# A change to a kernel

A Trainium2 kernel in raw Bass. Each change is traced through the code before it is run; then its result is given, and at the end why.

## The inputs

From the reference program:

~~~python
D_MODEL = 1024
BATCH = 1
SEQ = 256
DEPTH = 2
HEAD_DIM = 64
N_MIXERS = 4
GROUP_WIDTH = D_MODEL // N_MIXERS
N_HEADS = GROUP_WIDTH // HEAD_DIM
ROPE_THETA = 10000.0
EPS = 1e-6
Q_BLOCK = 128
NEG_INF = -1e30
NSA_CMP_LEN = 32
NSA_CMP_STRIDE = 16
NSA_SLC_LEN = 64
NSA_TOP_N = 16
NSA_WINDOW = 512
NSA_FORCED_LOCAL = 2
DIFF_HALF = HEAD_DIM // 2
MLSTM_CHUNK = 64
MLSTM_CONV = 4
DILATED_PATTERNS = ((128, 1), (512, 4), (2048, 16))
DILATED_PAD = 2048
D_FF = ((8 * D_MODEL + 3 * 256 - 1) // (3 * 256)) * 256
IN_SPLITS = (
    GROUP_WIDTH,
    HEAD_DIM, HEAD_DIM,
    HEAD_DIM, HEAD_DIM,
    HEAD_DIM, HEAD_DIM,
    3 * N_HEADS,
    GROUP_WIDTH, GROUP_WIDTH, GROUP_WIDTH,
    GROUP_WIDTH, GROUP_WIDTH,
    N_HEADS, N_HEADS, GROUP_WIDTH,
    GROUP_WIDTH, GROUP_WIDTH, GROUP_WIDTH,
)
D_IN = sum(IN_SPLITS)
DEPTH_2 = 4
N_MIXERS_2 = 3
N_RET = len(range(0, DEPTH_2, N_MIXERS_2))
N_CF = len(range(1, DEPTH_2, N_MIXERS_2))
RET_HEADS = 4
RET_CHUNK = 128
def setup_inputs(seed=0):
    out = dict(first_inputs(seed))
    for name, value in second_inputs(seed + 1).items():
        if name != "x":
            out[name + "_2"] = value
    return out
def setup_inputs(seed=0):
    import zlib
    import numpy as np
    out = dict(_drawn_inputs(seed))
    spreads = {}
    factors = {'mlstm_norm': 2.957,
     'cf_b_pw1_2': 6.452,
     'cf_b_dw_2': 3.1,
     'cf_ln_b_2': 7.535,
     'cf_b_pw2_2': 4.303}
    for name, (base, spread) in spreads.items():
        noise = np.random.default_rng([zlib.crc32(name.encode()), seed]).standard_normal(out[name].shape)
        drawn = base * np.exp(spread * noise) if base else spread * noise
        out[name] = jnp.asarray(drawn.astype(out[name].dtype))
    for name, factor in factors.items():
        out[name] = (out[name] * factor).astype(out[name].dtype)
    return out
~~~

## The kernel

This version passes the check below. Parts that the changes do not touch are left out, as marked.

~~~python
import math
from contextlib import ExitStack
import numpy as np
import concourse.bass as bass
from concourse import mybir
from concourse.alu_op_type import AluOpType as ALU
F32 = mybir.dt.float32
FR = mybir.dt.float32r
I32 = mybir.dt.int32
ACT = mybir.ActivationFunctionType
AX = mybir.AxisListType
P = 128
S = 256
DM = 1024
DIN = 2964
FF1 = 2816
FF2 = 4096
EPS = 1e-6
LN_EPS = 1e-5
NEG = -1e30
# ... lines 21 to 27 stand in the diff
C_BQ, C_BK, C_BV, C_CU, C_CV, C_CI, C_CO = 652, 908, 1164, 1420, 1676, 1932, 1940
C_DQ, C_DK, C_DV = 2196, 2452, 2708
T_AQ, T_KC, T_VC, T_KS, T_KW, T_AR, T_BQ, T_BK, T_DQ, T_DK, T_MQ, T_MK = 0, 2, 3, 4, 5, 6, 8, 10, 12, 14, 12, 14
V_L = 314
V_NM, V_NF, V_CW, V_CB, V_PK, V_PV, V_WQ, V_WK = 0, 8, 16, 24, 26, 42, 58, 186
V_NG = 2 * V_L
V_GN = V_NG + 64
V_B1 = V_GN + 32
V_DW = V_B1 + 16
V_BD = V_DW + 248
V_LG = V_BD + 8
V_LB = V_LG + 8
# ... lines 40 to 63 left out
    def put(at, a):
        a = np.asarray(a, np.float32).reshape(2, P, -1)
        k[:, at:at + 2 * a.shape[2]] = a.transpose(1, 0, 2).reshape(P, -1)
# ... lines 67 to 97 left out
class Queue:
    def __init__(self, sem):
        self.sem, self.count, self.ops = sem, 0, []
    def __call__(self, fn, *after, inc=True):
        if inc:
            self.count += 1
        self.ops.append((fn, after, self.sem if inc else None, 1))
        return (self.sem, self.count)
    def dma(self, fn, sem, value, *after):
        self.ops.append((fn, after, sem, 16))
        return (sem, value)
    def issue(self, eng):
        seen = {}
        for fn, after, sem, n in self.ops:
# ... lines 112 to 120 left out
            if sem is not None:
# ... lines 122 to 125 left out
    def get(self):
        return self.idle.pop(0)
    def put(self, i, *tokens):
        self.idle.append((i, tokens))
def build(nc, A):
    ctx = ExitStack()
    with ctx:
        def sb(name, shape, dt=F32, c=ctx):
            return c.enter_context(nc.sbuf_tensor(name, shape, dt))
        sem = lambda name: ctx.enter_context(nc.semaphore(name))
        s_pe, s_act, s_dve, s_pool = sem("s_pe"), sem("s_act"), sem("s_dve"), sem("s_pool")
# ... lines 137 to 140 left out
        PE, SA, DV, PO, SP = Queue(s_pe), Queue(s_act), Queue(s_dve), Queue(s_pool), Queue(None)
# ... lines 142 to 144 left out
        X = sb("X", [P, 2, DM])
        AH = sb("AH", [P, 8, S], FR)
        AL = sb("AL", [P, 8, S], FR)
        VT = sb("VT", [P, 8, S])
        XS = sb("XS", [P, 2, DM])
        VEC = sb("VEC", [P, NV])
# ... lines 151 to 158 stand in the diff
        G = AR[:, 0:2 * DM].rearrange("p (a n) -> p a n", a=2)
        st_at = [0]
# ... lines 161 to 167 stand in the diff
        rD, rW, rH = Ring(3), Ring(2), Ring(2)
        ID = KC[:, K_ID:K_ID + P]
# ... lines 170 to 180 left out
        def bc(ap, axis, n):
            a = ap.unsqueeze(axis)
            shape = list(a.shape)
            shape[axis] = n
            return a.to_broadcast(shape)
        t_x = SP.dma(lambda e: e.dma_start(X[:, :, :], A["x"].rearrange("(t p) d -> p t d", p=P)), s_x, 16)
        t_vec = SP.dma(lambda e: e.dma_start(VEC[:, :], A["vec"]), s_vec, 16)
        t_const = SP.dma(lambda e: e.dma_start(KC[:, :], A["const"][:, 0:K_DM]), s_const, 16)
        t_row = SP.dma(lambda e: e.dma_start(ROW[:, :], A["row"][0:1, 0:2 * R_L].to_broadcast([P, 2 * R_L])), s_row, 16)
        t_ones = PO(lambda e: e.memset(ONES[:, :], 1.0))
        t_mh = PO(lambda e: e.memset(MH[:, :], -0.5))
# ... lines 192 to 212 left out
        for i in range(4):
# ... lines 214 to 226 left out
            else:
                for col in (1024, 2048, 0, 1536, 2560, 512):
                    matrix(A["sc_w_in"][0], col, 512, DM)
                for nb in range(2):
                    matrix(A["sc_w_out"][0], nb * 512, 512, DM)
            for b in range(9):
# ... lines 233 to 238 stand in the diff
        hl_free = {}
        ready = {}
        state = {"load": 0, "conv": 0, "use": 0}
# ... lines 242 to 259 left out
        def convert_next():
            c = state["conv"]
            if c >= len(chunks):
                return
            state["conv"] += 1
            src, kt, n = chunks[c]
            if isinstance(src, list):
                hl_free[c] = hl_free.get(c - NHL, ())
                return
            r, h, m = raw[c % NRAW], c % NHL, kt * n
            loaded = loaded_at[c]
            free = hl_free.get(c - NHL, ())
            th = SA(lambda e: e.activation(wh[h][:, 0:m], r[:, 0:m], ACT.Copy), loaded, *free)
            tl = DV(lambda e: e.tensor_tensor(wl[h][:, 0:m], r[:, 0:m], wh[h][:, 0:m].bitcast(F32), ALU.subtract), loaded, th, *free)
            raw_free[c] = (th, tl)
            ready[c] = (th, tl)
            while state["load"] < len(chunks) and state["load"] - NRAW in raw_free:
                load_next()
        for _ in range(NRAW):
            load_next()
        for _ in range(2):
            convert_next()
        def use():
            if isinstance(chunks[state["use"]][0], list):
                state["use"] += 1
                convert_next()
            c = state["use"]
            state["use"] += 1
            _, kt, n = chunks[c]
            view = lambda t: t[c % NHL][:, 0:kt * n].rearrange("p (k n) -> p k n", k=kt)
            return c, kt, n, view(wh), view(wl), ready[c]
        def rows_times(acth, actl, nk, after, seed=None):
            for out in rows_steps(acth, actl, nk, after, seed):
                pass
            return out
        def rows_steps(acth, actl, nk, after, seed=None):
            slot, free = rD.get()
            ps = psD[slot]
            k0 = 0
            if seed is not None:
# ... lines 300 to 322 stand in the diff
                c, kt, n, H_, L_, got = use()
                for k in range(kt):
                    kk = k0 + k
                    for f in range(n // P):
                        o = ps[:, f // 2, (f % 2) * S:(f % 2) * S + S]
                        h, lo = H_[:, k, f * P:(f + 1) * P], L_[:, k, f * P:(f + 1) * P]
                        a, b = acth[:, kk, :], actl[:, kk, :]
                        first = kk == 0 and f % 2 == 0
                        w = tuple(got) + tuple(free) + tuple(after(kk))
                        PE(lambda e, o=o, w_=h, m=a, s_=first: e.matmul(o, w_, m, start=s_, stop=False, skip_group_check=True), *w, inc=False)
                        PE(lambda e, o=o, w_=h, m=b: e.matmul(o, w_, m, start=False, stop=False, skip_group_check=True), inc=False)
                        last = k == kt - 1 and f == n // P - 1
                        tok = PE(lambda e, o=o, w_=lo, m=a, z=kk == nk - 1: e.matmul(o, w_, m, start=False, stop=z, skip_group_check=True), inc=last)
# ... lines 336 to 342 stand in the diff
            w = tuple(got) + tuple(after)
            for k in range(kt):
# ... lines 345 to 352 left out
        def open_rows():
            (a, fa), (b, fb) = rD.get(), rD.get()
# ... lines 355 to 360 stand in the diff
            rH.put(x, tok)
        def get_wide():
            if rD.idle:
# ... lines 364 to 376 left out
        def split(hi, lo, src, *after):
            th = SA(lambda e: e.activation(hi, src, ACT.Copy), *after)
            tl = DV(lambda e: e.tensor_tensor(lo, src, hi.bitcast(F32), ALU.subtract), th, *after)
            return th, tl
        def rstd_of(ss, n, scale, eps, *after):
            ms, r = stat(n), stat(n)
            t = DV(lambda e: e.tensor_scalar(ms, ss, scale, eps, ALU.mult, ALU.add), *after)
            return r, PO(lambda e: e.tensor_tensor(r, ms, MH[:, 0:n], ALU.pow), t, t_mh)
# ... lines 385 to 400 left out
        vt_free = [[(), ()], [(), ()]]
        xs_free = [(), ()]
        def vt_wait():
            return tuple(x for y in vt_free for z in y for x in z)
        def vt_set(*tokens):
            for t in range(2):
# ... lines 407 to 451 stand in the diff
        prev_pe = ()
        def first_layer(l, xr, prev_pe):
# ... lines 454 to 456 left out
            Z = asb([P, 2, DIN])
            FT = asb([P, 16, S])
            CU = asb([P, 2, S + 4])
# ... lines 460 to 462 left out
            GBT = asb([P, H, S])
            BLK = [GBT[:, 2 * i:2 * i + 2, :].rearrange("p a (b n) -> p (a b) n", b=8) for i in range(2)]
            KB = Z[:, 0, C_CU:C_CU + S].rearrange("p (j n) -> p j n", j=2)
# ... lines 466 to 472 stand in the diff
            DNL = asb([P, 64])
            LM = UC[:, 0, 0:64]
            TM = UC[:, 0, :]
# ... lines 476 to 482 left out
            vt_in = vt_wait()
# ... lines 484 to 486 left out
            o_done = [[], []]
            k = {}
            def z_stream():
# ... lines 490 to 496 stand in the diff
                    rD.put(slot, ta, td)
                    k["z", col] = (ta, td)
                act_free[0] = (tok,)
# ... lines 500 to 523 left out
            def rope(a, dim, cc, sn, ns, *after):
                nh = a.shape[2]
                hf = dim // 2
                tmp = VF[:, 0:2 * nh * dim].rearrange("p (t h d) -> p t h d", t=2, h=nh)
# ... lines 528 to 534 stand in the diff
                k["rope"] = t_
                return t_
            def heads(col, nh, dim):
# ... lines 538 to 583 left out
            def softmax(t, q, kx, scale, bias, count, after):
# ... lines 585 to 600 left out
                if count is not None:
                    c_ = bc(KC[:, count + t * S:count + t * S + n], 1, H)
                    t4 = DV(lambda e: e.tensor_tensor(e_, e_, c_, ALU.mult), t3)
# ... lines 604 to 609 left out
            def values(col):
                return lambda kt, h: Z[:, kt, col + (h // 2) * P:col + (h // 2) * P + P]
# ... lines 612 to 619 stand in the diff
            lv = ROW[:, rb + R_LAM:rb + R_LAM + 128].rearrange("p (a c d) -> p a c d", a=2, c=2)
# ... lines 621 to 625 left out
            t_lam = DV(lambda e: e.scalar_tensor_tensor(lam, le[:, 0:1], lam_init, le[:, 1:2], ALU.add, ALU.subtract), t1)
# ... lines 627 to 656 left out
            def gates_prep():
# ... lines 658 to 677 left out
                t_f = DV(lambda e: e.tensor_copy(sg[:, 4], psW[w][:, 0:8].rearrange("p (t g) -> p t g", t=2)), tok)
                rW.put(w, t_f)
# ... lines 680 to 689 stand in the diff
                    tok = (tok,)
# ... lines 691 to 787 left out
                            t_c = DV(lambda e, w=w, q=q: e.tensor_copy(CS[0:32, 0, q * 64:(q + 1) * 64], psW[w][0:32, 0:64]), tok, k["qk"])
# ... lines 789 to 841 left out
                    k["oa", t] = DV(lambda e, t=t, a3=a3, cf=cf: e.tensor_tensor(osl(t, 0), a3, bc(cf, 2, 64), ALU.mult), tok, t1, *ofree)
                    rW.put(w, k["oa", t])
            def shared_keys(t, gi, ktile, vcol):
# ... lines 845 to 847 left out
                tz = DV(lambda e: e.tensor_tensor(in_order(cf), in_order(rz), by_pair(gate[:, t, 4 * gi + 4:4 * gi + 8]), ALU.mult), tz, k["gate"])
                yield from until(("oa", t), "qk")
                w, av, tok, rds = yield from weighted(t, e_, te, lambda kt, h: Z[:, kt, vcol:vcol + P])
# ... lines 851 to 860 stand in the diff
                for c in range(2):
                    sub = lambda tile: (lambda h: FT[(h % 2) * 64 + c * 32:(h % 2) * 64 + c * 32 + 32, tile + h // 2, :])
                    x, e_, te, rz, tz = yield from softmax(t, sub(T_BQ), sub(T_BK), 32.0 ** -0.5, K_CB, None, (k["b"],))
                    if c == 1:
                        tz = DV(lambda e, rz=rz: e.tensor_scalar(rz, rz, lam, None, ALU.mult), tz, t_lam)
                    w, av, tok, rds = yield from weighted(t, e_, te, values(C_BV))
                    rE.put(x, *rds)
# ... lines 868 to 877 stand in the diff
            def dilated(t):
                yield from until("d")
                x, e_, te, rz, tz = yield from softmax(t, lambda h: half(T_DQ, h), lambda h: half(T_DK, h), 0.125, K_DB, K_DC, (k["d"],))
# ... lines 881 to 891 left out
            together(z_stream(), tasks, WIDTH)
# ... lines 893 to 902 stand in the diff
            blocks, g_ready = [], {}
            first_free = vt_wait()
            nblk = -(-FF1 // 512)
# ... lines 906 to 917 stand in the diff
                    blocks.append(hidden(g4, nf, t1))
                    g_ready[b] = blocks[b][2]
                    act_free[0] = (tok,)
                if b:
# ... lines 922 to 933 stand in the diff
        for l in range(2):
            xr, prev_pe = first_layer(l, xr, prev_pe)
        gcount = [0, 0]
        def gains(G, i, src, *after):
            gcount[i] += 1
            return SP.dma(lambda e: e.dma_start(G[:, i, :], src.to_broadcast([P, DM])), s_g[i], 16 * gcount[i], *after)
# ... lines 940 to 971 stand in the diff
            kind, j = i % 3, i // 3
            def load_gains(*after):
                return gains(G, 0, A["norm_g"][i, 1:2, :], *g_free[0], *after), gains(G, 1, A["norm_g"][i, 3:4, :], *g_free[1], *after)
# ... lines 975 to 978 left out
            if kind == 0:
# ... lines 980 to 997 left out
                for dst, turn in ((SI, 0.0), (CO, 0.25)):
# ... lines 999 to 1007 left out
                    t1 = SA(lambda e, dst=dst: e.activation(dst[:, :], rr, ACT.Sin), t1)
                t_cs = t1
# ... lines 1010 to 1016 stand in the diff
                    t2 = DV(lambda e, p4=p4, b4=b4, SI=SI: e.tensor_tensor(b4, p4, bc(SI[:, :], 1, 4), ALU.mult), tok)
                    put_wide(slot, t2)
                    D = (QT if nb < 2 else KT)[:, (nb % 2) * 4:(nb % 2) * 4 + 4, :]
# ... lines 1020 to 1023 left out
                for h in range(H):
                    for s_ in range(2):
# ... lines 1026 to 1030 left out
                        m = slice(0, 256) if s_ == 0 else slice(256, 384)
                        t_pt = DV(lambda e, w=w, h=h, n=n, m=m, PT=PT, DMK=DMK: e.tensor_tensor(PT[:, h, m], psW[w][:, 0:n], DMK[:, h, m], ALU.mult), tok, t_dm)
# ... lines 1033 to 1039 stand in the diff
                t_v = (ta, t_v)
                acc, accfree = open_rows()
# ... lines 1042 to 1048 stand in the diff
                    for t in range(2):
                        w, free = rW.get()
# ... lines 1051 to 1064 left out
                def transposed_head(h):
# ... lines 1066 to 1068 left out
                    for t in range(2):
# ... lines 1070 to 1074 left out
                        tv.append(DV(lambda e, w=w, t=t, g=g: e.tensor_tensor(v4[:, :, t * P:(t + 1) * P], psW[w].rearrange("p (i n) -> p i n", i=4), g, ALU.mult), tp, *wait))
# ... lines 1076 to 1089 left out
            elif kind == 1:
                msb([P, 2, DM])
                HP = msb([P, 8, S + 30])
                HC = msb([P, 8, S])
# ... lines 1094 to 1146 stand in the diff
                    seeds[0] += 1
                    for t in range(2):
                        PE(lambda e, t=t, nb=nb: e.matmul(ps[:, t, :], ONES[0:1, :], B2[:, nb * 512:(nb + 1) * 512], start=True, stop=False), t_b2, *free, inc=False)
            else:
                msb([P, 2, DM])
                U = msb([P, 8, S + 2])
                CV = msb([P, 8, S])
                t_z = PO(lambda e, U=U: e.memset(U[:, :, 0:2], 0.0), *base)
                cr = {}
# ... lines 1156 to 1162 stand in the diff
                    ta = SA(lambda e, v4=v4, p4=p4: e.activation(v4, p4, ACT.Copy), tok, *vfree)
                    put_wide(slot, ta)
# ... lines 1165 to 1179 left out
                for b in range(2):
                    v4, t1 = cr[b]
# ... lines 1182 to 1188 stand in the diff
                for nb in range(2):
                    slot, ps, tok, _ = rows_times(xh, xl, nk, m_after, seed)
# ... lines 1191 to 1194 left out
            act_ready = norm_to_act(xr, V_NG + 16 * i + 8)
            acc, accfree = open_rows()
# ... lines 1197 to 1203 stand in the diff
                    t1 = SA(lambda e, r4=r4, p4=p4: e.activation(r4, p4, ACT.Relu), tok, *(first_free if b < 2 else blocks[b - 2][2]))
                    put_wide(slot, t1)
# ... lines 1206 to 1222 left out
        SP.ops.append((lambda e: e.wait_ge(s_out, 32), (), None, 0))
# ... lines 1224 to 1282 left out
~~~

## The check

Each version is built for the chip and then run in the instruction-level simulator with its race detector on. The run must end, and the outputs must be finite and agree with the reference within bounds. A version can fail by a data race, a semaphore race, a deadlock, NaN or inf, wrong values, a read of memory that it has not written, or a refusal by the build. The simulator fills memory that was never written with NaN and refuses most reads of bytes that still belong to an earlier tile.

## Change 1, to the kernel above

~~~diff
--- before.py
+++ after.py
@@ -21,7 +21,7 @@
 H = 4
 NRAW = 4
 NHL = 3
-WIDTH = 4
+WIDTH = 6
 CH = 2048
 ZB = ((1420, 512), (1932, 264), (0, 512), (512, 396), (908, 512), (2196, 512), (2708, 256))
 C_AQ, C_KC, C_VC, C_KS, C_VS, C_KW, C_VW, C_AG = 0, 256, 320, 384, 448, 512, 576, 640
@@ -151,8 +151,9 @@
         KC = sb("KC", [P, K_DM])
         ROW = sb("ROW", [P, 2 * R_L])
         ONES = sb("ONES", [P, P])
-        MH = sb("MH", [P, S])
-        ST = sb("ST", [P, 896])
+        MH = sb("MH", [P, 8])
+        DG = sb("DG", [P, 2, P])
+        ST = sb("ST", [P, 888])
         HH = [sb(f"HH{i}", [P, 4, S], FR) for i in range(2)]
         HL = [sb(f"HL{i}", [P, 4, S], FR) for i in range(2)]
         AR = sb("AR", [P, 16384])
@@ -161,7 +162,7 @@
         def stat(n):
             a = st_at[0]
             st_at[0] += n
-            assert st_at[0] <= 896
+            assert st_at[0] <= 888
             return ST[:, a:a + n]
         psD = [ctx.enter_context(nc.psum_tensor(f"psD{i}", [P, 2, 512], F32)) for i in range(4)]
         psW = [psD[3][:, i, :] for i in range(2)]
@@ -233,6 +234,7 @@
                 if b < 8:
                     matrix(A["mlp_w1"][i], b * 512, 512, DM)
                 rows(A["mlp_w2"][i], (b - 1) * 512, 512)
+        by_t = {}
         raw_free = {}
         raw_count = [0] * NRAW
         loaded_at = {}
@@ -300,23 +302,30 @@
                 seed(ps, free)
             while k0 < nk:
                 c, kt, n, H_, L_, got = use()
-                for k in range(kt):
-                    kk = k0 + k
-                    for t in range(2):
+                toks = []
+                for t in range(2):
+                    for k in range(kt):
+                        kk = k0 + k
                         o = ps[:, t, 0:n]
                         a = acth[:, kk, t * P:(t + 1) * P]
                         b = actl[:, kk, t * P:(t + 1) * P]
                         first = kk == 0 and seed is None
-                        w = tuple(got) + tuple(free) + tuple(after(kk))
+                        w = tuple(got) + tuple(free) + tuple(after(kk, t))
                         PE(lambda e, o=o, a=a, m=H_[:, k, :], f=first: e.matmul(o, a, m, start=f, stop=False), *w, inc=False)
                         PE(lambda e, o=o, a=a, m=L_[:, k, :]: e.matmul(o, a, m, start=False, stop=False), inc=False)
                         last = k == kt - 1
                         tok = PE(lambda e, o=o, a=b, m=H_[:, k, :], z=kk == nk - 1: e.matmul(o, a, m, start=False, stop=z), inc=last)
+                    toks.append(tok)
+                by_t[slot] = toks
                 hl_free[c] = (tok,)
                 k0 += kt
                 convert_next()
                 yield slot, ps, tok, n
         def cols_times(acth, actl, nk, after):
+            for out in cols_steps(acth, actl, nk, after):
+                pass
+            return out
+        def cols_steps(acth, actl, nk, after):
             slot, ps, free = get_wide()
             k0 = 0
             while k0 < nk:
@@ -336,7 +345,7 @@
                 hl_free[c] = (tok,)
                 k0 += kt
                 convert_next()
-            return slot, ps, tok, n // P
+                yield slot, ps, tok, n // P
         def rows_part(ps, hh, hl, kt, first, last, *after):
             c, kt_, n, H_, L_, got = use()
             assert kt_ == kt
@@ -355,6 +364,24 @@
             return [(a, psD[a]), (b, psD[b])], (fa, fb)
         def add_rows(acc, free, blk, first, last):
             x, kt, got = blk
+            if last:
+                two = [use(), use()]
+                for t in range(2):
+                    for nb in range(2):
+                        c, _, n, H_, L_, ready_ = two[nb]
+                        ps = acc[nb][1]
+                        for k in range(kt):
+                            o, a, b = ps[:, t, 0:n], HH[x][:, k, t * P:(t + 1) * P], HL[x][:, k, t * P:(t + 1) * P]
+                            PE(lambda e, o=o, a=a, m=H_[:, k, :]: e.matmul(o, a, m, start=False, stop=False), *ready_, *got, inc=False)
+                            PE(lambda e, o=o, a=a, m=L_[:, k, :]: e.matmul(o, a, m, start=False, stop=False), inc=False)
+                            tok = PE(lambda e, o=o, a=b, m=H_[:, k, :], z=k == kt - 1: e.matmul(o, a, m, start=False, stop=z), inc=k == kt - 1)
+                        by_t[acc[nb][0]] = (by_t[acc[nb][0]][0], tok) if t else (tok,)
+                        hl_free[c] = (tok,)
+                        acc[nb] = acc[nb][:2] + (tok,)
+                convert_next()
+                convert_next()
+                rH.put(x, tok)
+                return
             for nb in range(2):
                 tok = rows_part(acc[nb][1], HH[x], HL[x], kt, first, last, *got, *free[nb])
                 acc[nb] = acc[nb][:2] + (tok,)
@@ -407,45 +434,58 @@
                 for j in range(2):
                     vt_free[t][j] = tokens
         act_free = [()]
-        def transposed(src, t, gain, after, reads):
-            out = []
+        def of(ready_):
+            return lambda kk, t=None: [x for u in ((0, 1) if t is None else (t,)) for x in ready_[u][kk // 4]]
+        def transposed(src, t, gain, after, scale=None):
+            tv, vs, reads = [], [], []
             for j in range(2):
                 w, free = rW.get()
                 for i in range(4):
-                    tp = PE(lambda e, w=w, i=i, j=j: e.transpose(psW[w][:, i * P:(i + 1) * P], src[:, t, (4 * j + i) * P:(4 * j + i + 1) * P], ID),
-                            *after, *free, t_const, inc=i == 3)
+                    a = src[:, t, (4 * j + i) * P:(4 * j + i + 1) * P]
+                    if scale is None:
+                        tp = PE(lambda e, w=w, i=i, a=a: e.transpose(psW[w][:, i * P:(i + 1) * P], a, ID), *after, *free, t_const, inc=i == 3)
+                    else:
+                        tp = PE(lambda e, w=w, i=i, a=a: e.matmul(psW[w][:, i * P:(i + 1) * P], a, scale, start=True, stop=True), *after, *free, inc=i == 3)
                 v = VT[:, 4 * j:4 * j + 4, t * P:(t + 1) * P]
                 p3 = psW[w].rearrange("p (i n) -> p i n", i=4)
                 if gain is None:
-                    tv = DV(lambda e, v=v, p3=p3: e.tensor_copy(v, p3), tp, *vt_free[t][j])
+                    tv.append(DV(lambda e, v=v, p3=p3: e.tensor_copy(v, p3), tp, *vt_free[t][j]))
                 else:
                     g = bc(VEC[:, gain + 4 * j:gain + 4 * j + 4], 2, P)
-                    tv = DV(lambda e, v=v, p3=p3, g=g: e.tensor_tensor(v, p3, g, ALU.mult), tp, t_vec, *vt_free[t][j])
-                rW.put(w, tv)
-                th, tl = split(AH[:, 4 * j:4 * j + 4, t * P:(t + 1) * P], AL[:, 4 * j:4 * j + 4, t * P:(t + 1) * P], v, tv, *act_free[0])
-                vt_free[t][j] = (th, tl)
-                out += [th, tl]
+                    tv.append(DV(lambda e, v=v, p3=p3, g=g: e.tensor_tensor(v, p3, g, ALU.mult), tp, t_vec, *vt_free[t][j]))
+                rW.put(w, tv[j])
+                vs.append(v)
                 reads.append(tp)
-            return out
+            for j in range(2):
+                vt_free[t][j] = split(AH[:, 4 * j:4 * j + 4, t * P:(t + 1) * P], AL[:, 4 * j:4 * j + 4, t * P:(t + 1) * P], vs[j], tv[j], *act_free[0])
+            return list(vt_free[t]), tuple(reads)
+        def rstd_of_halves(ss, t0, t1):
+            part, ms, r = stat(1), stat(1), stat(1)
+            t0 = DV(lambda e: e.tensor_scalar(part, ss[:, 0:1], 1.0 / DM, EPS, ALU.mult, ALU.add), t0)
+            t1 = DV(lambda e: e.scalar_tensor_tensor(ms, ss[:, 1:2], 1.0 / DM, part, ALU.mult, ALU.add), t1, t0)
+            return r, PO(lambda e: e.tensor_tensor(r, ms, MH[:, 0:1], ALU.pow), t1, t_mh)
+        dg_free = [(), ()]
         def norm_to_act(x_ready, gain):
             ready_ = []
             for t in range(2):
-                ss = stat(1)
-                ta = SA(lambda e, t=t, ss=ss: e.activation(XS[:, t, :], X[:, t, :], ACT.Square, accum_out=ss), *x_ready[t], *xs_free[t])
-                r, tr = rstd_of(ss, 1, 1.0 / DM, EPS, ta)
-                ts = DV(lambda e, t=t, r=r: e.tensor_scalar(XS[:, t, :], X[:, t, :], r, None, ALU.mult), tr, ta, *x_ready[t])
-                reads = []
-                ready_ += transposed(XS, t, gain, [ts], reads)
-                xs_free[t] = tuple(reads)
+                ss, ts = stat(2), []
+                for nb in range(2):
+                    cut = slice(nb * 512, (nb + 1) * 512)
+                    ts.append(SA(lambda e, t=t, cut=cut, ss=ss, nb=nb: e.activation(XS[:, t, cut], X[:, t, cut], ACT.Square, accum_out=ss[:, nb:nb + 1]), x_ready[t][nb], *xs_free[t]))
+                xs_free[t] = tuple(ts)
+                r, tr = rstd_of_halves(ss, *ts)
+                td = DV(lambda e, t=t, r=r: e.tensor_scalar(DG[:, t, :], ID, r, None, ALU.mult), tr, t_const, *dg_free[t])
+                got, dg_free[t] = transposed(X, t, gain, (td, *x_ready[t]), DG[:, t, :])
+                ready_.append(got)
             return ready_
-        xr = [(t_x,), (t_x,)]
+        xr = [(t_x, t_x), (t_x, t_x)]
         def residual(nb_list, nk, acth, actl, after):
             toks = [[], []]
             for nb in range(2):
                 slot, ps, tok, n = rows_times(acth, actl, nk, after)
                 for t in range(2):
                     xs = X[:, t, nb * 512:(nb + 1) * 512]
-                    tx = DV(lambda e, xs=xs, ps=ps, t=t: e.tensor_tensor(xs, ps[:, t, :], xs, ALU.add), tok, *xr[t])
+                    tx = DV(lambda e, xs=xs, ps=ps, t=t: e.tensor_tensor(xs, ps[:, t, :], xs, ALU.add), by_t[slot][t], xr[t][nb])
                     toks[t].append(tx)
                 rD.put(slot, tx)
             return [tuple(toks[0]), tuple(toks[1])], tok
@@ -466,7 +506,7 @@
             VB = Z[:, 1, C_CU:C_CU + S]
             VF = VT[:, :, :].rearrange("p a b -> p (a b)")
             KR = VF[:, 1536:2048].rearrange("p (i t n) -> p i t n", i=2, t=2)
-            DG = VF[:, 1024:1536].rearrange("p (h n) -> p h n", h=H)
+            DQ = VF[:, 1024:1536].rearrange("p (h n) -> p h n", h=H)
             CS = UC[:, 1, :].rearrange("p (t n) -> p t n", t=2)
             PC = CU[:, 0, 0:P]
             SG = asb([P, 64])
@@ -490,7 +530,7 @@
                 for col, n in ZB:
                     while not rD.idle:
                         yield
-                    for slot, ps, tok, n in rows_steps(AH, AL, 8, lambda kk: act_ready):
+                    for slot, ps, tok, n in rows_steps(AH, AL, 8, of(act_ready)):
                         yield
                     ta = SA(lambda e, ps=ps, col=col, n=n: e.activation(Z[:, 0, col:col + n], ps[:, 0, 0:n], ACT.Copy), tok)
                     td = DV(lambda e, ps=ps, col=col, n=n: e.tensor_copy(Z[:, 1, col:col + n], ps[:, 1, 0:n]), tok)
@@ -528,7 +568,7 @@
                 c_ = bc(KC[:, cc:cc + 2 * dim].rearrange("p (t d) -> p t d", t=2), 2, nh)
                 s_ = bc(KC[:, sn:sn + dim].rearrange("p (t d) -> p t d", t=2), 2, nh)
                 n_ = bc(KC[:, ns:ns + dim].rearrange("p (t d) -> p t d", t=2), 2, nh)
-                DV(lambda e: e.tensor_tensor(tmp[:, :, :, 0:hf], a[:, :, :, hf:dim], n_, ALU.mult), *after, *vt_in, t_const)
+                DV(lambda e: e.tensor_tensor(tmp[:, :, :, 0:hf], a[:, :, :, hf:dim], n_, ALU.mult), *after, *vt_in, t_const, *([k["rope"]] if "rope" in k else []))
                 t_ = DV(lambda e: e.tensor_tensor(tmp[:, :, :, hf:dim], a[:, :, :, 0:hf], s_, ALU.mult))
                 t_ = DV(lambda e: e.tensor_tensor(a, a, c_, ALU.mult), t_)
                 t_ = DV(lambda e: e.tensor_tensor(a, a, tmp, ALU.add), t_)
@@ -612,8 +652,8 @@
             def head_norm(t, g, after):
                 o3 = osl(t, g)
                 ss = stat(4)
-                t_ = DV(lambda e: e.tensor_tensor(tm3, o3, o3, ALU.mult), after, k["qk"])
-                t_ = DV(lambda e: e.tensor_reduce(ss, tm3, AX.X, ALU.add), t_)
+                t_ = DV(lambda e: e.tensor_tensor(tm3, o3, o3, ALU.mult), after, k["qk"], k.get("tm", k["qk"]))
+                k["tm"] = t_ = DV(lambda e: e.tensor_reduce(ss, tm3, AX.X, ALU.add), t_)
                 r, t_ = rstd_of(ss, 4, 1.0 / 64, EPS, t_)
                 yield
                 return o3, DV(lambda e: e.tensor_tensor(o3, o3, bc(r, 2, 64), ALU.mult), t_)
@@ -680,10 +720,10 @@
                 t_gg = DV(lambda e: e.tensor_tensor(sg[:, 5], Z[:, :, C_CI:C_CI + 4], sg[:, 4], ALU.subtract), t_f)
                 tok = ()
                 for s_ in range(2):
-                    t1 = DV(lambda e, s_=s_: e.tensor_tensor(DG.rearrange("p (i j) n -> p i j n", i=2), bc(bc(ID, 1, 2), 1, 2), bc(by_pair(sg[:, 5, s_, :]), 3, P), ALU.mult), t_gg, *vt_in, t_const, *tok)
+                    t1 = DV(lambda e, s_=s_: e.tensor_tensor(DQ.rearrange("p (i j) n -> p i j n", i=2), bc(bc(ID, 1, 2), 1, 2), bc(by_pair(sg[:, 5, s_, :]), 3, P), ALU.mult), t_gg, *vt_in, t_const, *tok)
                     yield
                     w2, free = yield from slot_of(rW)
-                    tok = PE(lambda e, w2=w2: e.matmul(psW[w2], ONES[:, :], DG, start=True, stop=True), t1, *free)
+                    tok = PE(lambda e, w2=w2: e.matmul(psW[w2], ONES[:, :], DQ, start=True, stop=True), t1, *free)
                     t_gb = SA(lambda e, w2=w2, s_=s_: e.activation(GBT[:, :, s_ * P:(s_ + 1) * P], psW[w2].rearrange("p (h n) -> p h n", h=H), ACT.Copy), tok)
                     rW.put(w2, t_gb)
                     vt_out.append(tok)
@@ -851,10 +891,10 @@
                 rE.put(x, *rds)
                 yield
                 pv = av[:, :, 0:64] if gi == 0 else av[:, :, 64:128]
-                t1 = DV(lambda e: e.tensor_tensor(tm3, pv, bc(cf, 2, 64), ALU.mult), tok, tz, k["qk"])
+                t1 = DV(lambda e: e.tensor_tensor(tm3, pv, bc(cf, 2, 64), ALU.mult), tok, tz, k["qk"], k.get("tm", k["qk"]))
                 rW.put(w, t1)
                 t1 = DV(lambda e: e.tensor_tensor(opair(t), opair(t), tm3.rearrange("p (i j) d -> p i j d", i=2), ALU.add), t1, k["oa", t])
-                k["oa", t] = t1
+                k["oa", t] = k["tm"] = t1
                 o_done[t].append(t1)
             def differential(t):
                 yield from until("b", "qk")
@@ -868,10 +908,10 @@
                     yield
                     for pv, hs, pl in parts(av):
                         dst = osl(t, 1, hs) if c == 0 else tm3[:, hs, :]
-                        t1 = DV(lambda e, dst=dst, pv=pv, pl=pl, rz=rz: e.tensor_tensor(dst, pv, bc(rz[:, pl], 2, 64), ALU.mult), tok, tz, *ofree, k["qk"])
+                        t1 = DV(lambda e, dst=dst, pv=pv, pl=pl, rz=rz: e.tensor_tensor(dst, pv, bc(rz[:, pl], 2, 64), ALU.mult), tok, tz, *ofree, k["qk"], k.get("tm", k["qk"]))
                     rW.put(w, t1)
                 o3 = osl(t, 1)
-                t1 = DV(lambda e: e.tensor_tensor(o3, o3, tm3, ALU.subtract), t1)
+                k["tm"] = t1 = DV(lambda e: e.tensor_tensor(o3, o3, tm3, ALU.subtract), t1)
                 o3, t1 = yield from head_norm(t, 1, t1)
                 t1 = DV(lambda e: e.tensor_tensor(o3, o3, bc(DNL[:, :], 1, H), ALU.mult), t1, t_dn)
                 o_done[t].append(t1)
@@ -893,10 +933,9 @@
             vt_set(k["rope"], *vt_out)
             act_ready = []
             for t in range(2):
-                reads = []
-                act_ready += transposed(O, t, None, o_done[t], reads)
-                xs_free[t] = tuple(reads)
-            xr, tok = residual(None, 8, AH, AL, lambda kk: act_ready)
+                got, xs_free[t] = transposed(O, t, None, o_done[t])
+                act_ready.append(got)
+            xr, tok = residual(None, 8, AH, AL, of(act_ready))
             act_free[0] = (tok,)
             act_ready = norm_to_act(xr, vb + V_NF)
             acc, accfree = open_rows()
@@ -906,12 +945,12 @@
             for b in range(nblk + 1):
                 if b < nblk:
                     nf = min(4, FF1 // P - 4 * b)
-                    slot, ps, tok, _ = cols_times(AH, AL, 8, lambda kk: act_ready)
+                    slot, ps, tok, _ = cols_times(AH, AL, 8, of(act_ready))
                     g4 = VT[:, 4 * (b % 2):4 * (b % 2) + nf, :]
                     p4 = ps[:, :, :].rearrange("p a (b n) -> p (a b) n", b=2)[:, 0:nf, :]
                     t1 = SA(lambda e, g4=g4, p4=p4: e.activation(g4, p4, ACT.Silu), tok, *(first_free if b < 2 else g_ready[b - 2]))
                     put_wide(slot, t1)
-                    slot, ps, tok, _ = cols_times(AH, AL, 8, lambda kk: act_ready)
+                    slot, ps, tok, _ = cols_times(AH, AL, 8, of(act_ready))
                     p4 = ps[:, :, :].rearrange("p a (b n) -> p (a b) n", b=2)[:, 0:nf, :]
                     t1 = DV(lambda e, g4=g4, p4=p4: e.tensor_tensor(g4, p4, g4, ALU.mult), tok, t1)
                     put_wide(slot, t1)
@@ -922,12 +961,13 @@
                     add_rows(acc, accfree, blocks[b - 1], b == 1, b == nblk)
             vt_set(*g_ready[nblk - 2], *g_ready[nblk - 1])
             out = [[], []]
-            for nb, (slot, ps, tok) in enumerate(acc):
-                for t in range(2):
+            for t in range(2):
+                for nb, (slot, ps, tok) in enumerate(acc):
                     xs = X[:, t, nb * 512:(nb + 1) * 512]
-                    tx = DV(lambda e, xs=xs, ps=ps, t=t: e.tensor_tensor(xs, ps[:, t, :], xs, ALU.add), tok, *xr[t])
+                    tx = DV(lambda e, xs=xs, ps=ps, t=t: e.tensor_tensor(xs, ps[:, t, :], xs, ALU.add), by_t[slot][t], xr[t][nb])
                     out[t].append(tx)
-                rD.put(slot, tx)
+                    if t:
+                        rD.put(slot, tx)
             xr = [tuple(out[0]), tuple(out[1])]
             prev_pe = (tok,)
             return xr, prev_pe
@@ -940,32 +980,44 @@
         def post_norm(slots, G, i, t_g, xr):
             out = []
             for t in range(2):
-                ss = stat(2)
-                for nb, (slot, ps, tok) in enumerate(slots):
-                    ta = SA(lambda e, t=t, nb=nb, ps=ps, ss=ss: e.activation(XS[:, t, nb * 512:(nb + 1) * 512], ps[:, t, :], ACT.Square, accum_out=ss[:, nb:nb + 1]), tok, *xs_free[t])
-                s1 = stat(1)
-                t1 = DV(lambda e, ss=ss, s1=s1: e.tensor_tensor(s1, ss[:, 0:1], ss[:, 1:2], ALU.add), ta)
-                r, tr = rstd_of(s1, 1, 1.0 / DM, EPS, t1)
+                ss, ts, ty = stat(2), [], []
+                for nb, (slot, ps, _) in enumerate(slots):
+                    junk = VT[:, 4 * nb:4 * nb + 4, t * P:(t + 1) * P]
+                    p3 = ps[:, t, :].rearrange("p (i n) -> p i n", i=4)
+                    ts.append(SA(lambda e, nb=nb, ss=ss, junk=junk, p3=p3: e.activation(junk, p3, ACT.Square, accum_out=ss[:, nb:nb + 1]), by_t[slot][t], *vt_free[t][nb]))
+                    vt_free[t][nb] = (ts[nb],)
+                def times_gain(nb):
+                    y, ps, g = XS[:, t, nb * 512:(nb + 1) * 512], slots[nb][1], G[:, i, nb * 512:(nb + 1) * 512]
+                    ty.append(DV(lambda e, t=t: e.tensor_tensor(y, ps[:, t, :], g, ALU.mult), ts[nb], t_g, *xs_free[t]))
+                times_gain(0)
+                r, tr = rstd_of_halves(ss, *ts)
+                times_gain(1)
+                if t == 1:
+                    for nb in range(2):
+                        rD.put(slots[nb][0], ts[nb], ty[nb])
                 toks = []
-                for nb, (slot, ps, tok) in enumerate(slots):
+                for nb in range(2):
                     y = XS[:, t, nb * 512:(nb + 1) * 512]
                     xx = X[:, t, nb * 512:(nb + 1) * 512]
-                    t2 = DV(lambda e, y=y, ps=ps, t=t, r=r, nb=nb: e.scalar_tensor_tensor(y, ps[:, t, :], r, G[:, i, nb * 512:(nb + 1) * 512], ALU.mult, ALU.mult), tr, ta, t_g)
-                    if t == 1:
-                        rD.put(slot, t2)
-                    toks.append(DV(lambda e, y=y, xx=xx: e.tensor_tensor(xx, xx, y, ALU.add), t2, *xr[t]))
+                    toks.append(DV(lambda e, y=y, xx=xx, r=r: e.scalar_tensor_tensor(xx, y, r, xx, ALU.mult, ALU.add), tr, ty[nb], xr[t][nb]))
                 xs_free[t] = tuple(toks)
                 out.append(tuple(toks))
+            t2 = ty[1]
             return out, t2
         g_free = [prev_pe, prev_pe]
         t_g = gains(G, 0, A["norm_final"].rearrange("(a n) -> a n", a=1), *g_free[0])
         for t in range(2):
-            ss = stat(1)
-            ta = SA(lambda e, t=t, ss=ss: e.activation(XS[:, t, :], X[:, t, :], ACT.Square, accum_out=ss), *xr[t], *xs_free[t])
-            r, tr = rstd_of(ss, 1, 1.0 / DM, EPS, ta)
-            t1 = DV(lambda e, t=t, r=r: e.scalar_tensor_tensor(X[:, t, :], X[:, t, :], r, G[:, 0, :], ALU.mult, ALU.mult), tr, ta, t_g, *xr[t])
-            xr[t] = (t1,)
-            xs_free[t] = (ta,)
+            ss, ts, toks = stat(2), [], []
+            for nb in range(2):
+                cut = slice(nb * 512, (nb + 1) * 512)
+                ts.append(SA(lambda e, t=t, ss=ss, cut=cut, nb=nb: e.activation(XS[:, t, cut], X[:, t, cut], ACT.Square, accum_out=ss[:, nb:nb + 1]), xr[t][nb], *xs_free[t]))
+            r, tr = rstd_of_halves(ss, *ts)
+            for nb in range(2):
+                cut = slice(nb * 512, (nb + 1) * 512)
+                t1 = DV(lambda e, t=t, r=r, cut=cut: e.scalar_tensor_tensor(X[:, t, cut], X[:, t, cut], r, G[:, 0, cut], ALU.mult, ALU.mult), tr, t_g, ts[nb], xr[t][nb])
+                toks.append(t1)
+            xr[t] = tuple(toks)
+            xs_free[t] = tuple(ts)
         g_free[0] = (t1,)
         base = prev_pe
         def second_layer(i, xr, base):
@@ -1010,7 +1062,7 @@
                 vt_set(t1)
                 tb = (t_cs,)
                 for nb in range(4):
-                    slot, ps, tok, _ = cols_times(AH, AL, 8, lambda kk: act_ready)
+                    slot, ps, tok, _ = cols_times(AH, AL, 8, of(act_ready))
                     p4 = ps[:, :, :].rearrange("p a (b n) -> p (a b) n", b=2)
                     a4, b4 = VT[:, 0:4, :], VT[:, 4:8, :]
                     t1 = DV(lambda e, p4=p4, a4=a4, CO=CO: e.tensor_tensor(a4, p4, bc(CO[:, :], 1, 4), ALU.mult), tok, *tb)
@@ -1033,7 +1085,7 @@
                         rW.put(w, t_pt)
                 t_g0, t_g1 = load_gains(tok)
                 for nb in range(4):
-                    slot, ps, tok, _ = rows_times(AH, AL, 8, lambda kk: act_ready)
+                    slot, ps, tok, _ = rows_times(AH, AL, 8, of(act_ready))
                     ta = SA(lambda e, ps=ps, nb=nb, V=V: e.activation(V[:, 0, nb * 512:(nb + 1) * 512], ps[:, 0, :], ACT.Copy), tok)
                     t_v = DV(lambda e, ps=ps, nb=nb, V=V: e.tensor_copy(V[:, 1, nb * 512:(nb + 1) * 512], ps[:, 1, :]), tok)
                     rD.put(slot, ta, t_v)
@@ -1042,7 +1094,7 @@
                 y_tok, blocks, ga_free = {}, {}, [(), ()]
                 def gated(h):
                     ga = GA[h % 2]
-                    slot, ps, tok, _ = rows_times(AH, AL, 8, lambda kk: act_ready)
+                    slot, ps, tok, _ = rows_times(AH, AL, 8, of(act_ready))
                     t_ga = SA(lambda e: e.activation(ga, ps[:, :, :], ACT.Silu), tok, *ga_free[h % 2], *base)
                     rD.put(slot, t_ga)
                     act_free[0] = (tok,)
@@ -1094,53 +1146,102 @@
                 MN = msb([P, S])
                 SQ = msb([P, 8, S])
                 B2 = msb([P, DM])[0:1, :]
+                DW = [msb([P, 16, P]) for _ in range(3)]
                 t_z = PO(lambda e, HP=HP: e.memset(HP[:, :, 0:30], 0.0), *base)
                 t_b2 = SP.dma(lambda e, B2=B2: e.dma_start(B2[:, :], A["row"][0:1, R_B2:R_B2 + DM]), s_row, 32, *base)
-                tc = ()
-                conv = []
+                conv = {}
                 vfree = vt_wait()
+                jobs = [(f, k0, min(31, k0 + 16)) for f in (4, 5, 6) for k0 in (0, 16)]
+                dw_ready, dw_used = {}, {}
+                def diagonals(n):
+                    f, k0, k1 = jobs[n]
+                    m = k1 - k0
+                    dst, wv = DW[n % 3][:, 0:m, :], VEC[:, V_DW + 31 * f + k0:V_DW + 31 * f + k1]
+                    dw_ready[n] = PO(lambda e: e.tensor_tensor(dst, bc(ID, 1, m), bc(wv, 2, P), ALU.mult), *base, t_vec, t_const, *([dw_used[n - 3]] if n > 2 else []))
+                for n in range(3):
+                    diagonals(n)
+                def taps(tiles, th):
+                    tk = {}
+                    for k in range(31):
+                        for f in tiles:
+                            w = VEC[:, V_DW + 31 * f + k:V_DW + 31 * f + k + 1]
+                            o, x = HC[:, f, :], HP[:, f, k:S + k]
+                            if k == 0:
+                                b = VEC[:, V_BD + f:V_BD + f + 1]
+                                tk[f] = DV(lambda e, o=o, x=x, w=w, b=b: e.tensor_scalar(o, x, w, b, ALU.mult, ALU.add), th, t_z, *base)
+                            else:
+                                tk[f] = DV(lambda e, o=o, x=x, w=w: e.scalar_tensor_tensor(o, x, w, o, ALU.mult, ALU.add), tk[f])
+                            conv[f] = tk[f]
+                            yield
+                def some(steps, n):
+                    for _ in zip(range(n), steps):
+                        pass
+                early = iter(())
                 for b in range(2):
-                    slot, ps, tok, _ = cols_times(AH, AL, 8, lambda kk: act_ready)
+                    for slot, ps, tok, _ in cols_steps(AH, AL, 8, of(act_ready)):
+                        some(early, 20)
                     p4 = ps[:, :, :].rearrange("p a (b n) -> p (a b) n", b=2)
                     for f in range(4):
                         col = V_B1 + 8 + 4 * b + f
                         ta = SA(lambda e, b=b, f=f, col=col, p4=p4: e.activation(VT[:, 4 * b + f, :], p4[:, f, :], ACT.Sigmoid, bias=VEC[:, col:col + 1]), tok, *vfree)
                     put_wide(slot, ta)
-                    slot, ps, tok, _ = cols_times(AH, AL, 8, lambda kk: act_ready)
+                    for slot, ps, tok, _ in cols_steps(AH, AL, 8, of(act_ready)):
+                        some(early, 20)
                     q4 = ps[:, :, :].rearrange("p a (b n) -> p (a b) n", b=2)
                     for f in range(4):
                         col = V_B1 + 4 * b + f
                         th = DV(lambda e, b=b, f=f, col=col, q4=q4, HP=HP: e.scalar_tensor_tensor(HP[:, 4 * b + f, 30:S + 30], q4[:, f, :], VEC[:, col:col + 1], VT[:, 4 * b + f, :], ALU.add, ALU.mult), tok, ta, *base)
                     put_wide(slot, th)
-                    vt_set(th)
-                    for f in range(4 * b, 4 * b + 4):
-                        wv = VEC[:, V_DW + 31 * f:V_DW + 31 * f + 31]
-                        t1 = DV(lambda e, f=f, wv=wv, HP=HP, HC=HC: e.tensor_scalar(HC[:, f, :], HP[:, f, 0:S], wv[:, 0:1], VEC[:, V_BD + f:V_BD + f + 1], ALU.mult, ALU.add), th, t_z, *base)
-                        for k in range(1, 31):
-                            t1 = DV(lambda e, f=f, k=k, wv=wv, HP=HP, HC=HC: e.scalar_tensor_tensor(HC[:, f, :], HP[:, f, k:S + k], wv[:, k:k + 1], HC[:, f, :], ALU.mult, ALU.add), t1)
-                        conv.append(t1)
+                    if b == 0:
+                        early = taps((0, 1, 2, 3), th)
+                vt_set(th)
                 act_free[0] = (tok,)
+                for _ in early:
+                    pass
+                for n, (f, k0, k1) in enumerate(jobs):
+                    if k0 == 0:
+                        w, free = rW.get()
+                    for k in range(k0, k1):
+                        tok = PE(lambda e, w=w, k=k, f=f, d=DW[n % 3][:, k - k0, :]: e.matmul(psW[w][:, 0:S], d, HP[:, f, k:S + k], start=k == 0, stop=k == 30),
+                                 dw_ready[n], th, t_z, *free, inc=k == k1 - 1)
+                    dw_used[n] = tok
+                    if n + 3 < len(jobs):
+                        diagonals(n + 3)
+                    if k1 == 31:
+                        conv[f] = SA(lambda e, w=w, f=f: e.activation(HC[:, f, :], psW[w][:, 0:S], ACT.Identity, bias=VEC[:, V_BD + f:V_BD + f + 1]), tok, *base)
+                        rW.put(w, conv[f])
+                for _ in taps((7,), th):
+                    pass
+                order = (0, 1, 2, 3, 7, 4, 5, 6)
                 w, free = rW.get()
-                for f in range(8):
-                    tok = PE(lambda e, w=w, f=f, HC=HC: e.matmul(psW[w][:, 0:S], ONES[:, :], HC[:, f, :], start=f == 0, stop=f == 7), conv[f], t_ones, *free, inc=f == 7)
-                t1 = DV(lambda e, w=w, MN=MN: e.tensor_scalar(MN[:, :], psW[w][:, 0:S], 1.0 / DM, None, ALU.mult), tok)
+                for f in order:
+                    tok = PE(lambda e, w=w, f=f, HC=HC: e.matmul(psW[w][:, 0:S], ONES[:, :], HC[:, f, :], start=f == 0, stop=f == 6), conv[f], t_ones, *free, inc=f == 6)
+                t1 = DV(lambda e, w=w, MN=MN: e.tensor_scalar(MN[:, :], psW[w][:, 0:S], 1.0 / DM, None, ALU.mult), tok, *base)
                 rW.put(w, t1)
-                t1 = DV(lambda e, MN=MN, HC=HC: e.tensor_tensor(HC[:, :, :], HC[:, :, :], bc(MN[:, :], 1, 8), ALU.subtract), t1)
-                t2 = SA(lambda e, SQ=SQ, HC=HC: e.activation(SQ[:, :, :], HC[:, :, :], ACT.Square), t1)
                 w, free = rW.get()
-                for f in range(8):
-                    tok = PE(lambda e, w=w, f=f, SQ=SQ: e.matmul(psW[w][:, 0:S], ONES[:, :], SQ[:, f, :], start=f == 0, stop=f == 7), t2, *free, inc=f == 7)
-                t2 = DV(lambda e, w=w, MN=MN: e.tensor_scalar(MN[:, :], psW[w][:, 0:S], 1.0 / DM, LN_EPS, ALU.mult, ALU.add), tok, t1)
+                centred = []
+                for j in range(2):
+                    h4, q4 = HC[:, 4 * j:4 * j + 4, :], SQ[:, 4 * j:4 * j + 4, :]
+                    tc = DV(lambda e, h4=h4: e.tensor_tensor(h4, h4, bc(MN[:, :], 1, 4), ALU.subtract), t1)
+                    t2 = SA(lambda e, h4=h4, q4=q4: e.activation(q4, h4, ACT.Square), tc, *base)
+                    centred.append(tc)
+                    for f in range(4 * j, 4 * j + 4):
+                        tok = PE(lambda e, w=w, f=f, SQ=SQ: e.matmul(psW[w][:, 0:S], ONES[:, :], SQ[:, f, :], start=f == 0, stop=f == 7), t2, *free, inc=f == 7)
+                t2 = DV(lambda e, w=w, MN=MN: e.tensor_scalar(MN[:, :], psW[w][:, 0:S], 1.0 / DM, LN_EPS, ALU.mult, ALU.add), tok, *centred)
                 rW.put(w, t2)
-                t2 = PO(lambda e, MN=MN: e.tensor_tensor(MN[:, :], MN[:, :], MH[:, :], ALU.pow), t2)
-                t2 = DV(lambda e, MN=MN, HC=HC: e.tensor_tensor(HC[:, :, :], HC[:, :, :], bc(MN[:, :], 1, 8), ALU.mult), t2)
+                t2 = SA(lambda e, MN=MN: e.activation(MN[:, :], MN[:, :], ACT.Sqrt), t2)
+                t2 = DV(lambda e, MN=MN: e.reciprocal(MN[:, :], MN[:, :]), t2)
+                scaled = []
+                for j in range(2):
+                    h4 = HC[:, 4 * j:4 * j + 4, :]
+                    scaled.append(DV(lambda e, h4=h4: e.tensor_tensor(h4, h4, bc(MN[:, :], 1, 4), ALU.mult), t2, centred[j]))
                 cr = {}
                 for f in range(8):
-                    t3 = SA(lambda e, f=f, SQ=SQ, HC=HC: e.activation(SQ[:, f, :], HC[:, f, :], ACT.Silu, bias=VEC[:, V_LB + f:V_LB + f + 1], scale=VEC[:, V_LG + f:V_LG + f + 1]), t2, tok)
+                    t3 = SA(lambda e, f=f, SQ=SQ, HC=HC: e.activation(SQ[:, f, :], HC[:, f, :], ACT.Silu, bias=VEC[:, V_LB + f:V_LB + f + 1], scale=VEC[:, V_LG + f:V_LG + f + 1]), scaled[f // 4], tok)
                     if f % 4 == 3:
                         cr[f // 4] = split(AH[:, f - 3:f + 1, :], AL[:, f - 3:f + 1, :], SQ[:, f - 3:f + 1, :], t3, *act_free[0])
                 xh, xl, nk = AH, AL, 8
-                m_after = lambda kk, cr=cr: cr[kk // 4]
+                m_after = lambda kk, t=None, cr=cr: cr[kk // 4]
                 seeds = [0]
                 def seed(ps, free, B2=B2, t_b2=t_b2, seeds=seeds):
                     nb = seeds[0]
@@ -1156,7 +1257,7 @@
                 vfree = vt_wait()
                 for b in range(2):
                     def four(b=b):
-                        slot, ps, tok, _ = cols_times(AH, AL, 8, lambda kk: act_ready)
+                        slot, ps, tok, _ = cols_times(AH, AL, 8, of(act_ready))
                         return slot, ps[:, :, :].rearrange("p a (b n) -> p (a b) n", b=2), tok
                     v4 = VT[:, 4 * b:4 * b + 4, :]
                     slot, p4, tok = four()
@@ -1182,7 +1283,7 @@
                     cr[b] = split(AH[:, 4 * b:4 * b + 4, :], AL[:, 4 * b:4 * b + 4, :], v4, t1, tok)
                 vt_set(*cr[0], *cr[1])
                 xh, xl, nk = AH, AL, 8
-                m_after = lambda kk, cr=cr: cr[kk // 4]
+                m_after = lambda kk, t=None, cr=cr: cr[kk // 4]
                 seed = None
             if kind:
                 slots = []
@@ -1197,7 +1298,7 @@
             blocks, first_free = [], vt_wait()
             for b in range(9):
                 if b < 8:
-                    slot, ps, tok, _ = cols_times(AH, AL, 8, lambda kk: act_ready)
+                    slot, ps, tok, _ = cols_times(AH, AL, 8, of(act_ready))
                     act_free[0] = (tok,)
                     r4 = VT[:, 4 * (b % 2):4 * (b % 2) + 4, :]
                     p4 = ps[:, :, :].rearrange("p a (b n) -> p (a b) n", b=2)
~~~

### Trace

1. The hunks in order.
 - `WIDTH` goes 4 to 6.
 - `MH` becomes [P,8], `DG` [P,2,P] is new, and `ST` goes 896 to 888 with its assert.
 - `by_t` is added.
 - `rows_steps` becomes t-outer. `cols_steps` becomes a generator.
 - `add_rows` gets a `last` branch that takes two weight chunks.
 - `transposed` may scale by a diagonal. `rstd_of_halves`, `norm_to_act` and `residual` work per half.
 - The old `DG` in `VF` is renamed `DQ`. `rope` and the `tm3` users gain waits.
 - The MLP tail, `post_norm` (now using `VT` as scratch) and the final norm change.
 - Kind 1 gets `DW` tiles, PE convolution for f=4,5,6, and Sqrt plus reciprocal.

2. Space. `MH` drops 248*4 = 992 bytes and `ST` drops 32. `DG` adds 2*128*4 = 1024. The net is 0 bytes. Kind 1 in words: 2048 + HP 8*286=2288 + HC 2048 + MN 256 + SQ 2048 + B2 1024 = 9712, plus DW 3*2048=6144, gives 15856. `AR` has 16384 words, so it fits if `msb` draws on `AR`, as the unused first [P,2,DM] over `G` suggests.

3. Does `stat` overrun 888? `norm_to_act` takes 2+3 per t against 3 before: 4 more words per call. There are 2*2+4*2 = 12 calls, so 48, and the final norm adds 4. `post_norm` stays at 5 per t. The other `stat` calls are partly left out, so the total cannot be formed. `MH[:, 0:n]` needs n ≤ 8. The printed uses are 4 and 1, and the [P,S] use is replaced by Sqrt.

4. `rows_steps`. For t=0, k=0..kt-1 the output is bank `ps[:,0]`, then t=1 in bank `ps[:,1]`. `start` is kk==0 for each t, so each bank starts once. `inc=last` gives one token per t. `by_t[slot]` is overwritten per chunk and ends with the last chunk's tokens, which is the complete sum. Each accumulation group has its own bank, so no start clears another. PE matmuls complete in program order by the Trainium skill's TensorE page, so `hl_free[c] = (tok,)` at t=1 covers t=0 as well.

5. Are two `use()` calls in a row safe? Two conversions run ahead, so at use c the chunks c and c+1 are converted. After the matmuls two `convert_next()` calls convert c+2 (slot freed by c-1) and c+3 (slot freed by c, whose `hl_free[c]` was just set). If a list chunk lay between, `use` itself calls `convert_next`, which needs only c-1. `last` is never `first`, so `start=False` is right. For FF1 = 22 tiles the last block has kt=2 and `stop` falls at k=1. `by_t` gets `(tok,)` at t=0, then both tokens. This closes.

6. `transposed` with scale: `matmul(psW, a, scale)` is X_slice.T @ diag(r), [d, token] times r[token], which is the wanted value. Four start=True groups share a bank, but none accumulates further. The diagonal: `td` waits `tr`, `t_const`, `dg_free[t]`; PE waits `td` and both X halves. Rewriting `DG[:,t]` waits both `tp` tokens.

7. PE now reads `X` directly. Who orders the later X write? `residual` and the MLP tail wait `by_t[slot][t]`, a later PE token. `post_norm` waits `ty[nb]`, which waits `ts[nb]`, which waits `by_t`. The SA Square's read of X precedes `tr`, `td` and those matmuls. `XS` is no longer read by PE there, so `xs_free[t] = tuple(ts)` suffices.

8. `of(ready_)`: entries are `ready_[t] = [(th,tl),(th,tl)]`. `cols_steps` calls `after(kk)` and gets both t; rows get one t. `m_after` has `t=None`. The X tokens are pairs everywhere: `xr` initial, `toks`, `out`, final `tuple(toks)`.

9. `post_norm`: the scratch write to VT waits `vt_free[t][nb]` and stores its own token. A `vt_set` in the left-out lines might come later, but the by_t matmul depends on the splits that read VT, and the next VT write follows X, hence `ts`. ScalarE and VectorE on one PSUM bank: `ty` waits `ts[nb]`. SA on bank t=0 while PE fills t=1 touches different banks. The ring release at t=1 carries `ts[nb]` and `ty[nb]`, the last readers on each engine. For kind 0 `by_t` comes from the last `add_rows`.

10. MLP tail with t outer: `rD.put` occurs at t=1 for each slot, after both reads. `tok` after the loops is `acc[1]`'s, the final PE increment, so `prev_pe` holds.

11. Kind 1, `jobs`: (4,0,16),(4,16,31),(5,0,16)… six jobs. `diagonals(0..2)` fill three tiles. After job 0, `dw_used[0]` is set and `diagonals(3)` waits it. Job 5 uses DW[2], filled by `diagonals(5)` after `dw_used[2]`. m is 16 or 15, and the index `k-k0` is at most 14 in the second. Pool reads only SBUF (ID, VEC). PE waits `dw_ready[n], th, t_z`; `th` is the b=1 token, which covers tiles 4 to 7. start is at k=0 and stop at k=30, with one psW slot held over both jobs. The bias is added by Identity, matching `V_BD`.

12. `taps`: k=0 writes HC, and later steps wait `tk[f]`, so the same-engine read-after-write is fenced, which the VectorE page demands. `some` puts `range` first in `zip`, so no step is lost. What `some` leaves of the 4*31=124 steps is drained by `for _ in early`. Reads of HP tiles 0..3 do not overlap writes of 4..7. Tile 7 runs with the final `th`. Delayed `vt_set(th)` is harmless, since no VT user lies between, and `act_free` takes the last columns token.

13. Statistics. `order` ends at 6: start f==0, stop and inc f==6. Subtract waits `t1`, which waits PE. Squares in halves; the sum stops at f=7. The MN rewrite waits `centred`. Sqrt waits that, reciprocal waits Sqrt. `scaled` follows `tok`, so the Squares' reads of HC are finished. Silu's write to SQ waits `tok`. The input is variance + 1e-5, so the reciprocal stays finite.

14. `WIDTH = 6`: which scratch may more tasks share? `rope`'s tmp is fenced by `k["rope"]`; the second write is issued after the first one's wait. `tm3`: `shared_keys` writes and reads without a yield between, then sets `k["tm"]`. `differential` at c=1 goes straight to the subtract, which sets it. `head_norm` sets it at the reduce, before its yield. Each new writer waits the last reader. The mLSTM bodies and the ring-waiting helpers are left out, so other shared scratch and hold-and-wait over `rE` and `rW` cannot be judged there.

15. Does the rename leave a stale `DG`? The printed gate code writes and multiplies `DQ`, and `norm_to_act` sees the outer `DG`. Both are right.

16. Weighing: no printed line fails. The riskiest new access is PE reading `X` while later updates rewrite it, closed by `by_t[slot][t]` in the update. The remaining risk is the wider task window over left-out tasks, and the `stat` total. The forecast is a pass.

Verdict before the run: it passes the check (chance of passing: 77 in 100).

### Result

The version passed the check.

## Why change 1 passed

A near version failed with a data race:

~~~text
PsumBankConflict: PSUM bank conflict (core 0): DVE READ(psD2) and the earlier Activation READ(psD2) both use PSUM bank 4, partitions 0-31, and nothing orders them: the earlier instruction is Activation instruction #413 and engine DVE is only synchronized with Activation instructions through #412.
Prior Instruction I-1927 : ACT Activation wait:S[s_dve]>=771 out=[dt.float32@VT_set:[[2048, 128], [256, 4], [1, 128]], dt.float32@ST_set+630:[[888, 128], [1, 1]]] in=[dt.float32@psD2_set:[[1024, 128], [1, 512]], 0, 1, 0] func=ActivationFunctionType.Square  update:S[s_act]++1
[cut]
~~~

From that version to this one:

~~~diff
--- before.py
+++ after.py
@@ -985,13 +985,15 @@
                     junk = VT[:, 4 * nb:4 * nb + 4, t * P:(t + 1) * P]
                     p3 = ps[:, t, :].rearrange("p (i n) -> p i n", i=4)
-                    y = XS[:, t, nb * 512:(nb + 1) * 512]
-                    g = G[:, i, nb * 512:(nb + 1) * 512]
-                    tok = by_t[slot][t]
-                    ts.append(SA(lambda e, nb=nb, ss=ss, junk=junk, p3=p3: e.activation(junk, p3, ACT.Square, accum_out=ss[:, nb:nb + 1]), tok, *vt_free[t][nb]))
-                    ty.append(DV(lambda e, y=y, ps=ps, t=t, g=g: e.tensor_tensor(y, ps[:, t, :], g, ALU.mult), tok, t_g, *xs_free[t]))
+                    ts.append(SA(lambda e, nb=nb, ss=ss, junk=junk, p3=p3: e.activation(junk, p3, ACT.Square, accum_out=ss[:, nb:nb + 1]), by_t[slot][t], *vt_free[t][nb]))
                     vt_free[t][nb] = (ts[nb],)
-                    if t == 1:
-                        rD.put(slot, *ts, *ty)
+                def times_gain(nb):
+                    y, ps, g = XS[:, t, nb * 512:(nb + 1) * 512], slots[nb][1], G[:, i, nb * 512:(nb + 1) * 512]
+                    ty.append(DV(lambda e, t=t: e.tensor_tensor(y, ps[:, t, :], g, ALU.mult), ts[nb], t_g, *xs_free[t]))
+                times_gain(0)
                 r, tr = rstd_of_halves(ss, *ts)
+                times_gain(1)
+                if t == 1:
+                    for nb in range(2):
+                        rD.put(slots[nb][0], ts[nb], ty[nb])
                 toks = []
                 for nb in range(2):
~~~

The easiest break is in `post_norm`, where ScalarE squares a half of `psD` and VectorE multiplies the same half by the gain. Both only read, and both become ready on the PE token `by_t[slot][t]`.

In the near version the multiply waited on `tok, t_g, *xs_free[t]` and not on the Square. The message reports an ACT read and a DVE read of psD2 in bank 4, with DVE synchronized only through Activation #412 while the Square is #413. The DVE instruction itself is cut, but the gain multiplies are the only VectorE reads of `ps` that the near version issues before `rstd_of_halves` makes VectorE wait on both Squares. The ACT one is a Square of 512 columns with output in VT, which matches `junk`.

In the passing version `times_gain` waits on `ts[nb]`, the Square of that same bank. The Square of the other `nb` reads another slot's bank, so it may overlap. `rD.put(slots[nb][0], ts[nb], ty[nb])` then holds the slot until both readers finish.

The deciding rule is in the message and in the Trainium skill's PSUM page: two engines may not use one bank and quadrant at once, reads against reads included. There the chip raises `PSUM_COLLISION` and colliding readers mostly get wrong data. The two sources agree. Neither version was run on a chip.

The trace in hindsight. The forecast was right. Step 9 decided it: "`ty` waits `ts[nb]`" is exactly the order that the near version lacked, although the step gave it one clause and step 16 ranked reads of `X` as riskier.

Step 12 has one false reason: "no VT user lies between". The b=1 Sigmoid writes `VT[:, 4 * b + f, :]` and the gated product reads it. The Sigmoid uses the captured `vfree`, the product waits on the Sigmoid's token `ta`, and neither consults `vt_free`, so the delayed `vt_set(th)` is still sound.

Step 3's 12 calls and step 14's task bodies rested on left-out lines. The pass settles that the `stat` assert holds and that `WIDTH = 6` neither deadlocks nor races in the simulator.

To carry over. When a change lets ScalarE and VectorE both read one PSUM result, check that one waits on the other's token for that bank; a shared wait on the matmul does not separate the two reads.
